# A change to a kernel

A Trainium2 kernel in raw Bass. Each change is traced through the code before it is run; then its result is given, and at the end why.

## The inputs

From the reference program:

~~~python
D_MODEL = 1024
BATCH = 1
SEQ = 256
DEPTH = 2
RMS_EPS = 1e-6
CONV_WIDTH = 4
N_BRANCH = 3
LRU_WIDTH = 1024
LRU_BLOCKS = 16
LRU_BLOCK_DIM = LRU_WIDTH // LRU_BLOCKS
LRU_C = 8.0
GDN_HEADS = 8
GDN_DK = 128
GDN_DV = 128
GDN_QK_WIDTH = GDN_HEADS * GDN_DK
GDN_V_WIDTH = GDN_HEADS * GDN_DV
GDN_CHUNK = 64
RWKV_HEADS = 16
RWKV_HD = 64
RWKV_WIDTH = RWKV_HEADS * RWKV_HD
RWKV_DECAY_RANK = 64
RWKV_ICLR_RANK = 64
RWKV_GATE_RANK = 128
RWKV_GN_EPS = 64e-5
RWKV_SIZES = (RWKV_WIDTH, RWKV_WIDTH, RWKV_WIDTH, RWKV_DECAY_RANK, RWKV_ICLR_RANK, RWKV_GATE_RANK)
RWKV_IN_WIDTH = sum(RWKV_SIZES)
RWKV_OFFSETS = tuple(sum(RWKV_SIZES[:i + 1]) for i in range(len(RWKV_SIZES) - 1))
IN_SIZES = (LRU_WIDTH, LRU_WIDTH, 2 * GDN_QK_WIDTH + GDN_V_WIDTH, GDN_V_WIDTH, GDN_HEADS, GDN_HEADS, RWKV_IN_WIDTH, N_BRANCH * D_MODEL)
IN_WIDTH = sum(IN_SIZES)
IN_OFFSETS = tuple(sum(IN_SIZES[:i + 1]) for i in range(len(IN_SIZES) - 1))
PEER_HEADS = 8
PEER_NKEYS = 128
~~~

The reference program's inputs, by name, type and shape:

~~~text
x: float32 [1, 256, 1024]
norm_mix_w: float32 [2, 1024]
norm_ffn_w: float32 [2, 1024]
final_norm_w: float32 [1024]
w_in: float32 [2, 1024, 12560]
lru_conv_w: float32 [2, 4, 1024]
lru_conv_b: float32 [2, 1024]
lru_w_a: float32 [2, 16, 64, 64]
lru_b_a: float32 [2, 1024]
lru_w_x: float32 [2, 16, 64, 64]
lru_b_x: float32 [2, 1024]
lru_lambda: float32 [2, 1024]
gdn_conv_w: float32 [2, 4, 3072]
gdn_a_log: float32 [2, 8]
gdn_dt_bias: float32 [2, 8]
gdn_norm_w: float32 [2, 128]
rwkv_mu: float32 [2, 3328]
rwkv_w0: float32 [2, 1024]
rwkv_w_up: float32 [2, 64, 1024]
rwkv_a0: float32 [2, 1024]
rwkv_a_up: float32 [2, 64, 1024]
rwkv_g_up: float32 [2, 128, 1024]
rwkv_k_k: float32 [2, 1024]
rwkv_k_a: float32 [2, 1024]
rwkv_r_k: float32 [2, 16, 64]
rwkv_lnx_w: float32 [2, 1024]
rwkv_lnx_b: float32 [2, 1024]
merge_b: float32 [2, 3072]
p_lru: float32 [2, 1024, 1024]
p_gdn: float32 [2, 1024, 1024]
p_rwkv: float32 [2, 1024, 1024]
w_out: float32 [2, 1024, 1024]
peer_wq: float32 [2, 1024, 2048]
peer_keys: float32 [2, 8, 2, 128, 128]
peer_u: float32 [2, 16384, 1024]
peer_v: float32 [2, 16384, 1024]
~~~

## The kernel

This version passes the check below. Parts that the changes do not touch are left out, as marked.

~~~python
import math
from contextlib import ExitStack
import concourse.bass as bass
from concourse import mybir
F32 = mybir.dt.float32
U32 = mybir.dt.uint32
F32R = mybir.dt.float32r
ALU = mybir.AluOpType
ACT = mybir.ActivationFunctionType
AX = mybir.AxisListType
P = 128
T = 256
D = 1024
KT = D // P
# ... lines 15 to 20 left out
CH = 64
# ... lines 22 to 25 left out
NK = 128
# ... lines 27 to 31 left out
CONST_COLS = [("ident", P), ("ones", P), ("blk64", P), ("upto", P), ("after", P), ("gmask", 2 * P),
              ("restart", T), ("iota", P)]
class Steps:
    def __init__(self, sem, book, name, looped):
        self.sem, self.book, self.name, self.looped, self.n = sem, book, name, looped, 0
    def per(self):
        return self.book.get((self.name, "per"), 1)
    def prime(self, engine):
        engine.sem_inc(self.sem, self.per())
    def begin(self):
        self.n = 0
    def one(self, label=None):
        self.n += 1
        if label:
            self.book[self.name, label] = self.n
        return 1
    def end(self):
        self.book[self.name, "per"] = self.n
    def index(self, label):
        assert self.book.get("first") or (self.name, label) in self.book, (self.name, label)
        return self.book.get((self.name, label), 1)
    def at(self, label, i=0):
        return (i + 1) * self.per() + self.index(label) if self.looped else self.index(label)
    def before(self, label, i):
        return i * self.per() + self.index(label)
    def now(self, i=0):
        assert self.n > 0
        return (i + 1) * self.per() + self.n if self.looped else self.n
# ... lines 60 to 63 left out
def _program(nc, ctx, A, out, book):
# ... lines 65 to 69 left out
    def lsem(name):
        s = sem(name)
        cleared.append(s)
        return s
    def steps(name, looped=False):
        return Steps(lsem(name), book, name, looped)
    h = sb("h", [P, KT, T])
    made_of_shapes = sb("made_of_shapes", [P, sum(n for _, n in CONST_COLS)])
    def const(name, **kw):
        at = sum(n for other, n in CONST_COLS[:[x for x, _ in CONST_COLS].index(name)])
        v = made_of_shapes[:, at:at + dict(CONST_COLS)[name]]
# ... lines 81 to 85 left out
    after = const("after")
# ... lines 87 to 99 left out
    banks = [ctx.enter_context(nc.psum_tensor(f"bank{i}", [P, 512], F32)) for i in range(8)]
# ... lines 101 to 120 left out
    with nc.Block() as block:
        @block.sync
        def _(sp):
            sp.dma_start(h[:], A["x"]).then_inc(load_x, 16)
            sp.dma_start(made_of_shapes[:], A["consts"]).then_inc(load_x, 16)
            sp.dma_start(norm_w[:], A["norms"]).then_inc(load_x, 16)
            sp.wait_ge(load_x, 48)
    def rmsnorm(tag, w, dst, ahead=None):
# ... lines 129 to 133 left out
        scaled = lambda engine, ks: engine.tensor_tensor(dst[:, ks], hw[:, ks], rs.unsqueeze(1).to_broadcast([P, ks.stop - ks.start, T]), ALU.mult)
        with nc.Block() as block:
# ... lines 136 to 158 left out
            def _(a):
                for k in range(KT // 2, KT, 2):
                    a.activation(sq[:, k:k + 2], h[:, k:k + 2], ACT.Square).then_inc(S.sem, S.one(f"sq{k}"))
                for k in range(KT):
                    a.activation(hw[:, k], h[:, k], ACT.Copy, scale=w[:, k:k + 1]).then_inc(S.sem, S.one("hw"))
# ... lines 164 to 171 left out
    def project(te, ps, slot, x=None, ks=range(KT)):
# ... lines 173 to 176 left out
    class Split:
        PRIME = 4
        def __init__(self, name):
            self.high, self.low, self.used = (lsem(f"{name}_{x}") for x in ("w_high", "w_low", "w_used"))
        def cols(self, half):
            return slice(half * KT * P // 2, (half + 1) * KT * P // 2)
        def round(self, a, raw, n, parity, halves=(0, 1)):
            for half in halves:
                a.wait_ge(self.used, 2 * n + half + 1)
                a.activation(f32r(w_parts[:, 0, parity, self.cols(half)]), raw[:, self.cols(half)], ACT.Copy).then_inc(self.high, 1)
        def rest(self, v, raw, n, parity, halves=(0, 1)):
            for half in halves:
                v.wait_ge(self.high, 2 * n + half + 1)
                v.tensor_tensor(f32r(w_parts[:, 1, parity, self.cols(half)]), raw[:, self.cols(half)],
                                w_parts[:, 0, parity, self.cols(half)], ALU.subtract).then_inc(self.low, 1)
        def free(self, sp, n):
            sp.wait_ge(self.low, 2 * n + 2)
        def project(self, te, ps, n, parity, part, x_parts=x_parts):
# ... lines 195 to 204 left out
        def done(self, engine, n):
            engine.wait_ge(self.used, self.PRIME + 2 * n + 2)
        def skip(self, engine, sem, n, tiles, prime=0):
            engine.wait_ge(sem, prime + 2 * n)
            engine.sem_inc(sem, 2 * tiles)
# ... lines 210 to 231 left out
    class Lru:
# ... lines 233 to 255 left out
        def scalar(self, a, tile):
# ... lines 257 to 275 left out
            a.activation(ya, ya, ACT.Gelu_apprx_tanh).then_inc(S.sem, S.one("gelu"))
# ... lines 277 to 287 left out
        def vector(self, v, tile):
# ... lines 289 to 314 left out
            v.wait_ge(S.sem, S.at("gelu"))
            v.tensor_tensor(ya, ya, rr, ALU.mult).then_inc(V.sem, V.one("ya"))
            v.wait_ge(V.sem, V.now())
    halves = (slice(0, CH), slice(CH, P))
    passed, passed_act = lsem("rwB_passed"), lsem("rwB_passed_act")
    def invert64_pe(te, E, S, V, G, i, NLM, T_, TT, X, bX, bY, bYT, fill, whole=False):
        view = lambda b: b[:, 0:4 * CH].rearrange("p (m c) -> p m c", m=4)
        def blocks(out, left, right):
            for m in range(4):
                for rows in halves:
# ... lines 325 to 341 left out
    def invert64_act(a, E, S, i, X, bX, fill):
        for lev in range(1, N_LEVELS):
            a.wait_ge(E.sem, E.at(f"inv{lev}X", i))
            a.activation(X, bX[:, 0:4 * CH].rearrange("p (m c) -> p m c", m=4), ACT.Copy).then_inc(S.sem, S.one(f"inv{lev}X"))
            fill(lev)
    def invert64_vec(v, E, V, i, T_, TT, bY, bYT, fill, whole=None):
        view = lambda b: b[:, 0:4 * CH].rearrange("p (m c) -> p m c", m=4)
        for lev in range(1, N_LEVELS):
# ... lines 350 to 354 left out
            if last and whole is not None:
                for rows in halves:
# ... lines 357 to 360 left out
    gdn_params, lru_params = lsem("gd_params"), lsem("lru_params")
# ... lines 362 to 379 left out
    gdn_loaded = [lsem(f"gd_tile{s}") for s in range(4)]
    gdn_loaded_g = [lsem(f"gdG_tile{s}") for s in range(4)]
    merge_loaded = [lsem(f"mg_tile{s}") for s in range(4)]
    merge_loaded_out = [lsem(f"wo_tile{s}") for s in range(4)]
# ... lines 384 to 391 left out
    rwkv_loaded = [lsem(f"rw_tile{s}") for s in range(4)]
    rwkv_loaded_f = [lsem(f"rwF_tile{s}") for s in range(5)]
    rwkv_loaded_lora = lsem("rw_lora_tiles")
# ... lines 395 to 406 left out
    def rwkv_phase(l):
# ... lines 408 to 412 left out
        x_high, x_low = lsem("rw_x_high"), lsem("rw_x_low")
# ... lines 414 to 418 left out
        pload = lsem("rw_params")
# ... lines 420 to 452 left out
        with nc.Block() as block:
            @block.sync
            def _(sp):
# ... lines 456 to 464 left out
                with sp.Fori(1, NI) as i:
# ... lines 466 to 488 left out
            def pe_piece(te, i, j, first=False):
                s, part = divmod(j, 4)
                if part == 0:
                    if s == 2:
                        te.wait_ge(VA.sem, VA.at("shift0", i))
                    elif not first:
# ... lines 495 to 517 left out
            def vec_decays(v, i):
# ... lines 519 to 521 left out
                v.tensor_tensor(cm, cs, sg, ALU.subtract).then_inc(VA.sem, VA.one("cm"))
# ... lines 523 to 536 left out
            def vec_roots(v, i, half):
                at = slice(half * P, half * P + P)
# ... lines 539 to 577 left out
            def act_round(a, i, *whats, halves=(0, 1)):
                for what in whats:
                    s = "rkv".find(what)
                    a.wait_ge(loaded[s] if s >= 0 else loaded_f[int(what[1])], 16 * i + 16)
                    W.round(a, ring[:, s if s >= 0 else F_SLOT + int(what[1])], tile(what, i), parity(what), halves)
            def vec_rest(v, i, what, halves=(0, 1)):
                s = "rkv".find(what)
                W.rest(v, ring[:, s if s >= 0 else F_SLOT + int(what[1])], tile(what, i), parity(what), halves)
            def act_side(a, i, n):
# ... lines 587 to 590 left out
                if n == 0:
                    a.activation(ya[:, i], f_bank[n], ACT.Copy).then_inc(SF.sem, SF.one("f0"))
# ... lines 593 to 605 left out
            def act_piece(a, i, s):
# ... lines 607 to 610 left out
                a.activation(Z[:, s, :], ps_in[s], ACT.Copy, scale=col(i, "om_" + "rkv"[s])).then_inc(SA.sem, SA.one(f"z{s}"))
# ... lines 612 to 717 left out
            def _(te):
# ... lines 719 to 728 left out
                te.wait_ge(x_low, 2)
                for j in range(10):
                    pe_piece(te, 0, j, first=True)
                pe_sums(te, 0)
                for j in range(10, 12):
                    pe_piece(te, 0, j, first=True)
# ... lines 735 to 737 left out
                with te.Fori(0, NI - 1) as i:
                    pe_body(te, i, True)
                pe_body(te, NI - 1, False)
            def act_body(a, i, more):
# ... lines 742 to 763 left out
                a.activation(BK, b5[:, :].rearrange("p (m c) -> p m c", m=4), ACT.Copy).then_inc(S.sem, S.one("BK"))
# ... lines 765 to 767 left out
                a.activation(Vt, vps, ACT.Copy).then_inc(S.sem, S.one("Vt"))
                a.wait_ge(V.sem, V.before("y2", i))
                a.activation(gt, b6[:, T:2 * T], ACT.Copy).then_inc(S.sem, S.one("gate"))
# ... lines 771 to 774 left out
                a.activation(T_, b5[:, 0:4 * CH].rearrange("p (m c) -> p m c", m=4), ACT.Copy).then_inc(S.sem, S.one("invT"))
                a.wait_ge(E.sem, E.at("AV", i))
                a.activation(AVO, b6[:, :].rearrange("p (m c) -> p m c", m=4), ACT.Copy).then_inc(S.sem, S.one("AVO"))
                act_side(a, i, 1)
                invert64_act(a, E, S, i, X, b2, fill)
                for q in range(T // CH):
# ... lines 781 to 783 left out
                    rows = halves[q % 2]
                    a.activation(Um[rows], b7[rows, 0:P], ACT.Copy).then_inc(S.sem, S.one(f"U{q}"))
# ... lines 786 to 804 left out
            def _(a):
                for k in range(0, KT, KT // 2):
                    a.activation(f32r(x_parts[:, 0, k:k + KT // 2]), xn[:, k:k + KT // 2], ACT.Copy).then_inc(x_high, 1)
                act_round(a, 0, "r", "k")
                a.wait_ge(V0.sem, V0.at("made"))
                lora = lambda s: a.activation((WA, SG)[s], banks[2 + s][:, 0:T], ACT.Copy, scale=lom[:, s:s + 1])
# ... lines 811 to 824 left out
                act_round(a, 0, "v", halves=(0,))
                act_piece(a, 0, 0)
                act_decays(a, 0)
                act_round(a, 0, "v", halves=(1,))
# ... lines 829 to 833 left out
                with a.Fori(0, NI - 1) as i:
                    act_body(a, i, True)
                act_body(a, NI - 1, False)
            def vec_body(v, i, more):
# ... lines 838 to 883 left out
                for q in range(T // CH):
                    b, hf = divmod(q, 2)
                    rows = halves[hf]
# ... lines 887 to 943 left out
            def _(v):
                for n, k in enumerate(range(0, KT, KT // 2)):
                    v.wait_ge(x_high, n + 1)
                    v.tensor_tensor(f32r(x_parts[:, 1, k:k + KT // 2]), xn[:, k:k + KT // 2], x_parts[:, 0, k:k + KT // 2], ALU.subtract)\
                        .then_inc(x_low, 1)
# ... lines 949 to 975 left out
                for half in range(2):
                    vec_roots(v, 0, half)
# ... lines 978 to 982 left out
                with v.Fori(0, NI - 1) as i:
# ... lines 984 to 993 left out
            def _(g):
                G.prime(g)
                with g.Fori(0, NI) as i:
                    pool_body(g, i)
    def gdn_phase(l):
# ... lines 999 to 1034 left out
        with nc.Block() as block:
            @block.sync
            def _(sp):
# ... lines 1038 to 1040 left out
                with sp.Fori(1, NI) as i:
# ... lines 1042 to 1060 left out
            def pe_piece(te, i, s, parts=range(4), first=False):
                for part in parts:
                    if part == 0:
# ... lines 1064 to 1066 left out
                        elif not first:
# ... lines 1068 to 1088 left out
            def act_piece(a, i, s):
# ... lines 1090 to 1093 left out
                if s < 6:
                    w3 = par[:, 2 * i + s % 2, 4 * (s // 2) + 3:4 * (s // 2) + 4]
                    a.activation(Z[:, s, :], ps_a[s], ACT.Copy, scale=w3).then_inc(SA.sem, SA.one(f"z{s}"))
                else:
                    a.activation(Z[:, s, :], ps_a[s], ACT.Copy).then_inc(SA.sem, SA.one(f"z{s}"))
# ... lines 1099 to 1108 left out
            def pe_body(te, i, more):
# ... lines 1110 to 1152 left out
                for q in range(4):
                    for rows in halves:
# ... lines 1155 to 1210 left out
            def _(te):
# ... lines 1212 to 1220 left out
                pe_piece(te, 0, 0, first=True)
                pe_piece(te, 0, 1, first=True)
                lru.tensor(te)
                for s in range(2, 8):
                    pe_piece(te, 0, s, first=True)
# ... lines 1226 to 1231 left out
                with te.Fori(0, NI - 1) as i:
                    pe_body(te, i, True)
                pe_body(te, NI - 1, False)
            def act_body(a, i, more):
# ... lines 1236 to 1252 left out
                for q in range(4):
                    a.activation(Vt[:, q], four(b7)[:, q], ACT.Copy, scale=st[:, 1, q:q + 1]).then_inc(S.sem, S.one("Vt"))
                a.wait_ge(E.sem, E.at("kT", i))
                for q in range(4):
                    a.activation(Kt[:, q], four(b6)[:, q], ACT.Copy, scale=st[:, 3, q:q + 1]).then_inc(S.sem, S.one("Kt"))
                fill(0)
                a.wait_ge(E.sem, E.at("T0", i))
                a.activation(T_, b4[:, 0:4 * CH].rearrange("p (m c) -> p m c", m=4), ACT.Copy).then_inc(S.sem, S.one("invT"))
                invert64_act(a, E, S, i, X, b5, fill)
                a.wait_ge(E.sem, E.at("inv6X", i))
                a.activation(X[64:128], b5[64:128, 0:4 * CH].rearrange("p (m c) -> p m c", m=4), ACT.Copy).then_inc(S.sem, S.one("inv6X"))
# ... lines 1264 to 1266 left out
                a.activation(Us, two(b6), ACT.Copy).then_inc(S.sem, S.one("U0"))
                a.wait_ge(E.sem, E.at("S", i))
                a.activation(St, two(b4), ACT.Copy).then_inc(S.sem, S.one("S"))
                a.wait_ge(E.sem, E.at("O0", i))
                a.activation(O[:, 0], two(b7), ACT.Copy).then_inc(S.sem, S.one("O0"))
                fill(7)
                a.wait_ge(E.sem, E.at("U1", i))
                a.activation(Us, two(b6), ACT.Copy).then_inc(S.sem, S.one("U1"))
                a.wait_ge(E.sem, E.at("O1", i))
                a.activation(O[:, 1], two(b2), ACT.Copy).then_inc(S.sem, S.one("O1"))
# ... lines 1277 to 1282 left out
            def _(a):
                a.wait_ge(pload, 64)
                a.wait_ge(E0.sem, E0.at("ab"))
                a.activation(ab, b2[:, 0:32].rearrange("p (b j) -> p b j", b=NB), ACT.Copy).then_inc(S0.sem, S0.one("ab"))
# ... lines 1287 to 1298 left out
                a.activation(GA[:, 2], b3[:, 0:16], ACT.Copy).then_inc(S0.sem, S0.one())
                a.activation(GA[:, 3], b3[:, 16:32], ACT.Exp).then_inc(S0.sem, S0.one("erev"))
                with a.Fori(0, NI - 1) as i:
                    act_body(a, i, True)
                act_body(a, NI - 1, False)
            def vec_body(v, i, more):
# ... lines 1305 to 1325 left out
                for q in range(4):
                    v.tensor_scalar(DT[:, q], four(b4)[:, q], st[:, 2, q:q + 1], 0.0, ALU.subtract, ALU.min)\
# ... lines 1328 to 1346 left out
                for rows in halves:
# ... lines 1348 to 1389 left out
            def _(v):
# ... lines 1391 to 1410 left out
                with v.Fori(0, NI - 1) as i:
# ... lines 1412 to 1414 left out
            def _(g):
                G.prime(g)
                with g.Fori(0, NI) as i:
                    G.begin()
                    g.wait_ge(V.sem, V.at("NLT1", i))
                    for lev in range(1, N_LEVELS):
                        for rows in halves:
# ... lines 1422 to 1426 left out
    def merge_phase(l):
        V, V2, S = steps("mg_vec"), steps("wo_vec"), steps("mg_act")
        E, V0 = steps("mg_pe"), steps("mg0_vec")
        y_high, y_low = lsem("mg_y_high"), lsem("mg_y_low")
# ... lines 1431 to 1436 left out
        with nc.Block() as block:
# ... lines 1438 to 1470 left out
                W.round(a, ring[:, slot(n)], n, n % 2)
            def vec_rest(v, n):
                W.rest(v, ring[:, slot(n)], n, n % 2)
            @block.scalar
            def _(a):
                for n in range(2):
                    a.activation(f32r(x_parts[:, 0, some(n)]), yb[:, some(n)], ACT.Copy).then_inc(y_high, 1)
                for n in range(2):
                    act_round(a, n)
                for s in range(KT):
                    if s >= 2:
                        act_round(a, s)
                    a.wait_ge(V.sem, V.at(f"m{s}"))
                    a.activation(f32r(merged_parts[:, 0, s]), merged[:, s], ACT.Copy).then_inc(S.sem, S.one(f"high{s}"))
                for n in range(KT, NT):
                    act_round(a, n)
            @block.vector
            def _(v):
                for n in range(2):
                    v.wait_ge(y_high, n + 1)
                    v.tensor_tensor(f32r(x_parts[:, 1, some(n)]), yb[:, some(n)], x_parts[:, 0, some(n)], ALU.subtract).then_inc(y_low, 1)
                vec_rest(v, 0)
                v.tensor_tensor(zg[:, 0], zg[:, 0], zg[:, 2], ALU.add).then_inc(V0.sem, V0.one("sum"))
                v.wait_ge(V0.sem, V0.at("sum"))
                for s in range(KT):
                    if s < PLAIN:
                        v.wait_ge(E.sem, E.at(f"z{s}"))
                    else:
                        W.done(v, s - PLAIN)
                    v.tensor_tensor(zg[:, 1, s], zg[:, 1, s], banks[s % 4][:, 0:T], ALU.mult).then_inc(V.sem, V.one(f"t{s}"))
                    v.wait_ge(V.sem, V.now())
                    v.tensor_tensor(merged[:, s], zg[:, 0, s], zg[:, 1, s], ALU.add).then_inc(V.sem, V.one(f"m{s}"))
                    if s:
                        vec_rest(v, s)
                    v.wait_ge(S.sem, S.at(f"high{s}"))
                    v.tensor_tensor(f32r(merged_parts[:, 1, s]), merged[:, s], merged_parts[:, 0, s], ALU.subtract)\
                        .then_inc(V.sem, V.one(f"low{s}"))
                for s in range(KT):
                    if s + KT < NT:
                        vec_rest(v, s + KT)
                    W.done(v, KT - PLAIN + s)
                    v.tensor_tensor(h[:, s], h[:, s], banks[4 + s % 4][:, 0:T], ALU.add).then_inc(V2.sem, V2.one(f"h{s}"))
                v.wait_ge(V2.sem, V2.at("h7"))
    PQ = Region(PEER)
    scores = PQ(NB, 2 * PH, NK)
    GATES = arena[:, :].rearrange("p (j t) -> p j t", t=T)
    EARLY, KEPT, EARLY_FIRST = 16, 16, 4
    FIRST_EARLY = NK - EARLY
    early_in = [lsem(f"tu_in{s}") for s in range(8)]
    kept_in = [lsem(f"gu_in{s}") for s in range(2)]
    u_in = [lsem(f"ex_u_in{s}") for s in range(2)]
    v_in = [lsem(f"ex_v_in{s}") for s in range(2)]
    def kept_tile(sp, l, j2, n):
        sp.dma_start(u_ring[:, n], A["u"][l, j2 + n]).then_inc(kept_in[n], 16)
    def v_tile(sp, l, j, s):
        sp.dma_start(v_raw[:, s], A["v"][l, j]).then_inc(v_in[s], 16)
    def groups_of(engine, n, scale, per, one):
        with engine.Fori(0, n - 1) as i:
            for r in range(per):
# ... lines 1530 to 1535 stand in the diff
    query_region = Region(PQ.at_)
    query_keys = query_region(NQ, NK)
    query_region.at_ = max(query_region.at_, BRANCH + (2 * KT + 1) * T + 1)
    query_more = query_region(NQ - 8, KT * P)
    def query_tile(t):
        return ring[:, t] if t < 8 else query_more[:, t - 8]
    def query_first_loads(sp, l):
        sp.dma_start(query_keys, A["keys"][l]).then_inc(query_loaded_keys, 16)
        for t in range(NQ):
            sp.dma_start(query_tile(t), A["w_query"][l, t]).then_inc(query_loaded[t], 16)
    def peer_topk_phase(l):
        V, S, E = steps("tk_vec"), steps("tk_act"), steps("tk_pe")
        SQ, EQ = steps("pq_act", True), steps("pq_pe", True)
        SU, EU = steps("tu_act"), steps("tu_pe")
        r_ = Region(query_region.at_)
        q = r_(2, P)
        NS, HALF = 2 * PH, TOPK // 2
        ROWS = TOPK + 1
        left = r_(NS, NK)
        top, topi, topf = r_(NS, TOPK), r_(NS, TOPK, dt=U32), r_(NS, TOPK)
        cand, cand_left = r_(PH, ROWS * HALF), r_(PH, ROWS * HALF)
        best, pos = r_(PH, TOPK), r_(PH, TOPK, dt=U32)
        rowi, coli = r_(PH * TOPK, dt=U32), r_(PH * TOPK, dt=U32)
        row, col, rank0, second = (r_(PH * TOPK) for _ in range(4))
        eq = left.rearrange("p s k -> p (s k)").rearrange("p (x a) -> p x a", a=TOPK)
        out_e1, out_e2, out_gate = ([r_(PH, TOPK) for _ in range(NB)] for _ in range(3))
        gsum, dummy = r_(PH), r_(1)
        assert r_.at_ <= FIRST_EARLY * T
        WORST = -3.0e38
        side = lambda x, q: x.rearrange("p (h s) k -> p h s k", s=2)[:, :, q]
        flat = lambda x: x.rearrange("p h k -> p (h k)")
        with nc.Block() as block:
            @block.vector
            def _(v):
                def settled():
                    v.wait_ge(V.sem, V.now())
                    v.memset(dummy, 0.0).then_inc(V.sem, V.one())
                def best16(n, x, x_left, vals, idx):
                    settled()
                    for k in range(n):
                        v.max(vals[:, k, 0:HALF], x[:, k]).then_inc(V.sem, V.one())
                    settled()
                    for k in range(n):
                        v.max_index(idx[:, k, 0:HALF], vals[:, k, 0:HALF], x[:, k]).then_inc(V.sem, V.one())
                        v.match_replace(x_left[:, k], vals[:, k, 0:HALF], x[:, k], WORST).then_inc(V.sem, V.one())
                    settled()
                    for k in range(n):
                        v.max(vals[:, k, HALF:TOPK], x_left[:, k]).then_inc(V.sem, V.one())
                    settled()
                    for k in range(n):
                        v.max_index(idx[:, k, HALF:TOPK], vals[:, k, HALF:TOPK], x_left[:, k]).then_inc(V.sem, V.one())
                    v.wait_ge(V.sem, V.now())
                v.memset(dummy, 0.0).then_inc(V.sem, V.one())
                for i in range(NB):
                    e1, e2, gate = out_e1[i], out_e2[i], out_gate[i]
                    for g in range(4) if i == 0 else (3,):
                        some = slice(4 * g if i == 0 else 0, 4 * g + 4)
                        v.wait_ge(SQ.sem, SQ.at(f"s{g}", i))
                        best16(some.stop - some.start, scores[:, i, some], left[:, some], top[:, some], topi[:, some])
# ... lines 1595 to 1602 left out
                    v.tensor_tensor(gate, best, best[:, :, 0:1].to_broadcast([P, PH, TOPK]), ALU.subtract).then_inc(V.sem, V.one(f"e{i}"))
# ... lines 1604 to 1613 left out
                    for q, (dst, rank) in enumerate(((e1, rank0), (e2, col))):
# ... lines 1615 to 1623 left out
                        v.tensor_reduce(flat(dst), eq, AX.X, ALU.add).then_inc(V.sem, V.one(f"key{q}_{i}"))
# ... lines 1625 to 1641 left out
            def _(a):
# ... lines 1643 to 1648 left out
                def slots_out(i):
                    for n in range(3):
                        a.wait_ge(E.sem, E.at(f"t{n}_{i}"))
                        a.activation(slot_cols[n][:, i * P:(i + 1) * P], banks[4 + n][:, 0:P], ACT.Copy).then_inc(S.sem, S.one(f"c{n}_{i}"))
                SQ.prime(a)
                with a.Fori(0, NB) as b:
                    SQ.begin()
                    for t in range(NQ):
                        a.wait_ge(EQ.sem, EQ.at(f"q{t}", b))
                        a.activation(q[:, t % 2], banks[t % 2][:, 0:P], ACT.Copy).then_inc(SQ.sem, SQ.one(f"q{t}"))
                        if t % 4 == 3:
                            a.wait_ge(EQ.sem, EQ.at(f"s{t}", b))
                            g = t // 4
                            a.activation(scores[:, b, 4 * g:4 * g + 4], banks[2 + g % 2][:, :].rearrange("p (n k) -> p n k", n=4), ACT.Copy)\
# ... lines 1663 to 1675 left out
            def _(te):
# ... lines 1677 to 1685 left out
                with te.Fori(0, NB) as b:
                    EQ.begin()
                    for t in range(NQ):
                        te.wait_ge(query_loaded[t], 16)
                        te.wait_ge(SQ.sem, SQ.at(f"q{t - 2}", b) if t > 1 else SQ.before(f"q{NQ - 2 + t}", b))
                        for k in range(KT):
                            mm = te.matmul(banks[t % 2][:, 0:P], query_tile(t)[:, k * P:(k + 1) * P], xf[:, k, bass.ds(b * P, P)],
# ... lines 1693 to 1698 left out
                def early(m):
                    te.wait_ge(early_in[m % 8], 16 * (m // 8) + 16)
                    te.wait_ge(*((SQ.sem, SQ.at(("q14", "q15", "s2", "s3")[m], NB - 1)) if m < 4 else (SU.sem, SU.at(f"h{m - 4}"))))
                    for k in range(KT):
                        mm = te.matmul(banks[m % 4][:, 0:T], ring[:, m % 8, k * P:(k + 1) * P], xf[:, k], start=(k == 0), stop=(k == KT - 1))
                    mm.then_inc(EU.sem, EU.one(f"u{m}"))
                for i in range(NB):
                    for m in (range(EARLY_FIRST), range(EARLY_FIRST, EARLY))[i]:
                        early(m)
# ... lines 1708 to 1712 left out
    def peer_gate_phase(l):
        NG = T // 4
        FIRST = 4
        rows_vec, cols_vec, cols_act, made, moved, scaled, tile_done, tile_out = [lsem("gt_" + n) for n in (
# ... lines 1717 to 1719 left out
        last = lambda i, r, ahead: isinstance(i, int) and 8 * i + r + ahead >= NG
# ... lines 1721 to 1724 left out
        with nc.Block() as block:
            @block.vector
            def _(v):
# ... lines 1728 to 1742 left out
                groups_of(v, NG // 8, 1, 8, group)
                v.wait_ge(scaled, FIRST + NG)
            @block.tensor
            def _(te):
                def group(i, r):
                    te.wait_ge(cols_act, FIRST + 32 * i + 4 * r + 4)
                    te.wait_ge(rows_vec, FIRST + 8 * i + r + 1)
                    te.wait_ge(scaled, FIRST + 8 * i + r - 3)
                    for u in range(4):
                        mm = te.matmul(by_key(r)[:, :, u], rows(r)[:, u], cols(r)[:, u], start=True, stop=True)
                    mm.then_inc(made, 1)
                    n = r // 4
                    if r % 4 == 0:
                        te.wait_ge(kept_in[n], 16 * i + 16)
                        te.wait_ge(tile_out, FIRST + 2 * i + n - 1)
                    for k in range(2 * (r % 4), 2 * (r % 4) + 2):
                        mm = te.matmul(banks[4 + n][:, 0:T], u_ring[:, n, k * P:(k + 1) * P], xf[:, k], start=(k == 0), stop=(k == KT - 1))
                    if r % 4 == 3:
                        mm.then_inc(tile_done, 1)
                for x in (made, tile_done):
                    te.sem_inc(x, FIRST)
                te.wait_ge(scaled, FIRST)
                te.wait_ge(tile_out, FIRST)
                groups_of(te, NG // 8, 1, 8, group)
            @block.scalar
            def _(a_):
                def weigh(i, r):
                    a_.wait_ge(cols_vec, FIRST + 8 * i + r + 1)
                    for u in range(4):
                        a_.activation(cols(r)[:, u], cols(r)[:, u], ACT.Copy, scale=slotg[:, bass.ds(32 * i + 4 * r + u, 1)]).then_inc(cols_act, 1)
                def group(i, r):
                    if not last(i, r, 2):
                        weigh(i, r + 2)
                    a_.wait_ge(made, FIRST + 8 * i + r + 1)
                    a_.activation(GATES[:, 0:FIRST_EARLY, tokens(i, r)], by_key(r)[:, 0:FIRST_EARLY], ACT.Copy).then_inc(moved, 1)
                    if r % 4 == 3:
                        n = r // 4
                        a_.wait_ge(tile_done, FIRST + 2 * i + n + 1)
                        a_.activation(kept[:, bass.ds(2 * i + n, 1)], banks[4 + n][:, 0:T].unsqueeze(1), ACT.Gelu_apprx_tanh).then_inc(tile_out, 1)
                for x in (cols_act, moved, tile_out):
                    a_.sem_inc(x, FIRST)
                a_.wait_ge(made, FIRST)
                weigh(0, 0)
                weigh(0, 1)
                groups_of(a_, NG // 8, 1, 8, group)
                a_.wait_ge(moved, FIRST + NG)
                a_.wait_ge(tile_out, FIRST + KEPT)
            @block.sync
            def _(sp):
                sp.wait_ge(made, FIRST)
                v_tile(sp, l, 0, 0)
                v_tile(sp, l, 1, 1)
                with sp.Fori(1, KEPT // 2) as i:
                    for n in range(2):
                        sp.wait_ge(tile_done, FIRST + 2 * i + n - 1)
                        kept_tile(sp, l, 2 * i, n)
    def peer_expert_phase(l):
        FIRST = 4
        UJ = 4
        NA, NE, NU = KEPT, EARLY, NK - KEPT - EARLY
# ... lines 1803 to 1809 stand in the diff
        v_hi, v_lo = [v_parts[:, s, 0] for s in range(2)], [v_parts[:, s, 1] for s in range(2)]
        act = (slot1, slot2)
        ybanks = banks[4:8]
        y_out = arena[:, 0:4 * H].rearrange("p (n c) -> p n c", n=4)
        base = {"kept": 0, "early": NA, "new": NA + NE}
        column = {"kept": 0, "early": FIRST_EARLY, "new": KEPT}
        half = lambda n: slice(n * H, (n + 1) * H)
# ... lines 1817 to 1822 stand in the diff
                def value(kind, a, r):
                    sp.wait_ge(v_low, FIRST + 2 * (base[kind] + a + r) - 2)
                    v_tile(sp, l, column[kind] + a + r, r % 2)
                def key(a, r):
                    sp.dma_start(u_raw[:, r % 2], A["u"][l, KEPT + a + r]).then_inc(u_in[r % 2], 16)
                def kept_step(a, r):
                    if not (isinstance(a, int) and a + r < 2):
                        value("kept", a, r)
                def new_step(a, r):
                    value("new", a, r)
# ... lines 1833 to 1846 stand in the diff
            def _(te):
                def product(ps, w_hi, w_lo, x_hi, x_lo, start, stop, **kw):
                    te.matmul(ps, f32r(w_hi), f32r(x_hi), start=start, stop=False, **kw)
                    te.matmul(ps, f32r(w_hi), f32r(x_lo), start=False, stop=False, **kw)
                    return te.matmul(ps, f32r(w_lo), f32r(x_hi), start=False, stop=stop, **kw)
                def with_u(a, r):
                    for k in range(KT):
                        if k % (KT // 2) == 0:
                            te.wait_ge(u_low, FIRST + 2 * (a + r) + 1 + k // (KT // 2))
                        cols = slice(k * P, (k + 1) * P)
                        mm = product(banks[r % 4][:, 0:T], u_hi[:, cols], u_lo[:, cols], xhigh[:, k], xlow[:, k], k == 0, k == KT - 1)
                        if (k + 1) % (KT // 2) == 0:
                            mm.then_inc(hidden, 1)
                def with_v(kind, a, r):
                    s, p = r % 2, base[kind] + a + r
                    te.wait_ge(a_low, FIRST + p + 1)
                    for dh in range(2):
                        te.wait_ge(v_low, FIRST + 2 * p + 1 + dh)
# ... lines 1865 to 1873 stand in the diff
                def new_step(a, r):
                    if not ends(a, r, 2):
                        with_u(a, r + 2)
# ... lines 1877 to 1888 stand in the diff
                    te.wait_ge(out_vec, dh + 1)
                    te.wait_ge(out_act, dh + 1)
                    for d in range(KT // 2 * dh, KT // 2 * (dh + 1)):
                        for b in range(NB):
                            mm = te.transpose(banks[d // 2][:, (d % 2) * T + b * P:(d % 2) * T + (b + 1) * P],
                                              y_out[:, 2 * dh + b, (d % (KT // 2)) * P:(d % (KT // 2) + 1) * P], ident)
                        if d % 2:
                            mm.then_inc(turned, 1)
            @block.scalar
            def _(a_):
                def high_u(a, r):
                    a_.wait_ge(u_in[r % 2], 8 * a + 16 * (r // 2) + 16)
# ... lines 1901 to 1910 stand in the diff
                    p, s = base[kind] + a + r, r % 2
                    a_.wait_ge(mixed, FIRST + 2 * p - 2)
# ... lines 1913 to 1921 stand in the diff
                    if isinstance(a, int) and a + r >= NE - 2:
                        high_u(0, a + r - (NE - 2))
                def new_step(a, r):
                    a_.wait_ge(hidden, FIRST + 2 * (a + r) + 2)
                    a_.wait_ge(a_low, FIRST + NA + NE + a + r - 1)
                    a_.activation(act[r % 2], banks[r % 4][:, 0:T], ACT.Gelu_apprx_tanh).then_inc(gelu, 1)
                    if not ends(a, r, 2):
                        high_u(a, r + 2)
# ... lines 1930 to 1943 stand in the diff
                    a_.wait_ge(mixed, FIRST + 2 * NK - 1 + dh)
                    a_.activation(y_out[:, 2 * dh + 1], ybanks[2 * dh + 1][:, :], ACT.Copy).then_inc(out_act, 1)
            @block.vector
            def _(v):
                def low_u(a, r):
# ... lines 1949 to 1956 stand in the diff
                def low_act(kind, a, r):
                    s = r % 2
                    v.wait_ge(a_high, FIRST + base[kind] + a + r + 1)
                    v.tensor_tensor(f32r(act_low[:, s]), act[s] if kind != "early" else GATES[:, of(FIRST_EARLY + a, r)].rearrange("p j t -> p (j t)"),
                                    act_high[:, s], ALU.subtract).then_inc(a_low, 1)
# ... lines 1962 to 1969 stand in the diff
                    if isinstance(a, int) and a + r >= NE - 2:
                        low_u(0, a + r - (NE - 2))
                def new_step(a, r):
                    v.wait_ge(gelu, FIRST + a + r + 1)
                    v.tensor_tensor(act[r % 2].unsqueeze(1), act[r % 2].unsqueeze(1), GATES[:, of(KEPT + a, r)], ALU.mult).then_inc(gated, 1)
                    if not ends(a, r, 2):
                        low_u(a, r + 2)
                    low_act("new", a, r)
# ... lines 1978 to 1989 stand in the diff
                    v.wait_ge(mixed, FIRST + 2 * NK - 1 + dh)
                    v.tensor_copy(y_out[:, 2 * dh], ybanks[2 * dh][:, :]).then_inc(out_vec, 1)
                for n, y in enumerate(banks[0:KT // 2]):
                    v.wait_ge(turned, n + 1)
                    v.tensor_tensor(h[:, 2 * n:2 * n + 2], h[:, 2 * n:2 * n + 2], y[:, :].rearrange("p (d t) -> p d t", d=2), ALU.add)\
                        .then_inc(added, 1)
                v.wait_ge(added, KT // 2)
    final = Steps(sem("final_out"), book, "final", False)
    with nc.Fori(0, L) as l:
        with nc.sbuf_tensor("zg", [P, 3, KT, T], F32) as zg, nc.sbuf_tensor("ring", [P, 8, KT * P], F32) as ring, \
                nc.sbuf_tensor("made_of_shapes64", [P, 9, CH], F32) as consts64:
            ident64, rmask64, lmask64 = consts64[:, 0], consts64[:, 1:3], consts64[:, 3:9]
            rmsnorm("mixnorm", norm_w[:, 2 * l], xn, lambda sp: rwkv_first_tiles(sp, l))
            rwkv_phase(l)
            gdn_phase(l)
            merge_phase(l)
        peer_at = -(-nc.sbuf_base // 32) * 32
        with nc.sbuf_tensor("peer_area", [P, 62 * 256], F32):
            def place(name, at, *shape):
                assert at + 4 * math.prod(shape) <= 62 * 1024
                return nc.alloc_sbuf_tensor_at(name, [P, *shape], F32, offset=peer_at + at)
            xf, xlow = place("xf", 0, KT, T), place("xlow", 0, KT, T)
            xhigh, u_ring = place("xhigh", 8192, KT, T), place("u_ring", 8192, 2, KT * P)
            slots = place("slots", 16384, 2, T)
            slot1, slot2 = slots[:, 0], slots[:, 1]
            slotg = place("slot_gate", 18432, T)[:, :]
            slot_cols = (slot1, slot2, slotg)
            ring = place("ring2", 19456, 8, KT * P)
            oh1, oh2a = place("onehot_rows", 19456, 16, NK), place("onehot_cols", 27648, 8, NK)
            v_parts = place("v_parts", 18432, 2, 2, KT * P)
            v_raw = place("v_raw", 34816, 2, KT * P)
            kept = place("kept", 43008, KEPT, T)
            u_raw, u_parts = place("u_raw", 43008, 2, KT * P), place("u_parts", 51200, 2, KT * P)
            act_high, act_low = place("act_high", 59392, 2, T), place("act_low", 61440, 2, T)
            oh2b = place("onehot_cols2", 59392, 8, NK)
            rmsnorm("ffnnorm", norm_w[:, 2 * l + 1], xf[:, :], lambda sp: query_first_loads(sp, l))
            peer_topk_phase(l)
            peer_gate_phase(l)
            peer_expert_phase(l)
        with nc.Block() as block:
            @block.sync
            def _(sp):
                for s in cleared:
                    sp.sem_clear(s)
    del cleared[:]
    rmsnorm("outnorm", norm_w[:, 2 * L], xn)
    with nc.Block() as block:
        @block.sync
        def _(sp):
            sp.dma_start(out, xn).then_inc(final.sem, 16)
            sp.wait_ge(final.sem, 16)
def constants():
    import numpy as np
    s, t = np.arange(P)[:, None], np.arange(P)[None, :]
    same = s // CH == t // CH
    c = {"ident": s == t, "ones": s >= 0 * t, "blk64": same, "upto": s <= t, "after": s > t,
         "gmask": np.stack([s < t, s <= t], 1),
         "restart": np.broadcast_to(np.arange(T) % CH != 0, (P, T)), "iota": t + 0 * s}
    return np.concatenate([c[name].astype(np.float32).reshape(P, n) for name, n in CONST_COLS], 1)
# ... lines 2049 to 2065 left out
    at = 0
# ... lines 2067 to 2111 left out
def kernel(**inputs):
# ... lines 2113 to 2116 left out
    book = {"first": True}
    for _ in range(2):
        nc = bacc.Bacc("TRN2", target_bir_lowering=False, num_devices=1)
        A = {k: nc.dram_tensor("in_" + k, a.shape, mybir.dt.from_np(a.dtype), kind="ExternalInput").ap()
             for k, a in arrays.items()}
        out = nc.dram_tensor("out_y", (P, KT, T), F32, kind="ExternalOutput").ap()
        build(nc, A, out, book)
        book.pop("first", None)
# ... lines 2125 to 2127 left out
~~~

## The check

Each version is built for the chip and then run in the instruction-level simulator with its race detector on. The run must end, and the outputs must be finite and agree with the reference within bounds. A version can fail by a data race, a semaphore race, a deadlock, NaN or inf, wrong values, a read of memory that it has not written, or a refusal by the build. The simulator fills memory that was never written with NaN and refuses most reads of bytes that still belong to an earlier tile.

## Change 1, to the kernel above

~~~diff
--- before.py
+++ after.py
@@ -1530,6 +1530,12 @@
                 one(scale * i, r)
         for r in range(per):
             one(scale * (n - 1), r)
+    def groups_from(engine, n, per, one):
+        for r in range(per):
+            one(0, r)
+        with engine.Fori(1, n) as i:
+            for r in range(per):
+                one(per * i, r)
     NQ = 2 * PH
     query_loaded = [lsem(f"pq_tile{t}") for t in range(NQ)]
     query_loaded_keys = lsem("pq_keys")
@@ -1803,7 +1809,7 @@
         H = KT * P // 2
         names = ("u_high", "u_low", "v_high", "v_low", "hidden", "gelu", "gated", "a_high", "a_low", "mixed")
         u_high, u_low, v_high, v_low, hidden, gelu, gated, a_high, a_low, mixed = [lsem("ex_" + n) for n in names]
-        opened, closed, added = lsem("ex_opened"), lsem("ex_closed"), lsem("ex_added")
+        added = lsem("ex_added")
         x_high, x_low = lsem("ex_x_high"), lsem("ex_x_low")
         out_vec, out_act, turned = lsem("ex_out_vec"), lsem("ex_out_act"), lsem("ex_turned")
         u_hi, u_lo = u_parts[:, 0], u_parts[:, 1]
@@ -1817,6 +1823,8 @@
         ends = lambda a, r, ahead: isinstance(a, int) and a + r + ahead >= NU
         def of(a, r):
             return bass.ds(a + r, 1)
+        first = lambda kind, a, r: kind == "kept" and isinstance(a, int) and a + r == 0
+        NX = KT // UJ
         with nc.Block() as block:
             @block.sync
             def _(sp):
@@ -1833,14 +1841,12 @@
                     if not ends(a, r, 2):
                         sp.wait_ge(u_low, FIRST + 2 * (a + r) + 2)
                         key(a, r + 2)
+                groups_from(sp, NA // UJ - 1, UJ, kept_step)
                 for r in range(UJ):
-                    kept_step(0, r)
-                with sp.Fori(1, NA // UJ) as i:
-                    for r in range(UJ):
-                        kept_step(UJ * i, r)
-                sp.wait_ge(gated, FIRST + NA)
-                key(0, 0)
-                key(0, 1)
+                    kept_step(NA - UJ, r)
+                    if r % 2 == 0:
+                        sp.wait_ge(gated, FIRST + NA - UJ)
+                        key(0, r // 2)
                 groups_of(sp, NE // UJ, UJ, UJ, lambda a, r: value("early", a, r))
                 groups_of(sp, NU // UJ, UJ, UJ, new_step)
             @block.tensor
@@ -1865,9 +1871,11 @@
                         for b in range(NB):
                             tok = slice(b * P, (b + 1) * P)
                             mm = product(ybanks[2 * dh + b][:, :], act_high[:, s, tok], act_low[:, s, tok],
-                                         v_hi[s][:, half(dh)], v_lo[s][:, half(dh)], False, False, skip_group_check=True)
+                                         v_hi[s][:, half(dh)], v_lo[s][:, half(dh)], first(kind, a, r), False, skip_group_check=True)
                         mm.then_inc(mixed, 1)
                 def early_step(a, r):
+                    if isinstance(a, int) and a + r == NE - 2:
+                        te.wait_ge(x_low, KT)
                     if isinstance(a, int) and a + r >= NE - 2:
                         with_u(0, a + r - (NE - 2))
                     with_v("early", a, r)
@@ -1877,12 +1885,7 @@
                     with_v("new", a, r)
                 te.sem_inc(hidden, FIRST)
                 te.sem_inc(mixed, FIRST)
-                te.wait_ge(opened, 1)
-                for y in ybanks:
-                    mm = te.matmul(y[:, :], f32r(act_low[:, 0, 0:P]), f32r(act_low[:, :]), start=True, stop=False, skip_group_check=True)
-                mm.then_inc(closed, 1)
-                groups_of(te, NA // UJ, UJ, UJ, lambda a, r: with_v("kept", a, r))
-                te.wait_ge(x_low, 1)
+                groups_from(te, NA // UJ, UJ, lambda a, r: with_v("kept", a, r))
                 groups_of(te, NE // UJ, UJ, UJ, early_step)
                 groups_of(te, NU // UJ, UJ, UJ, new_step)
                 for dh in range(2):
@@ -1901,10 +1904,10 @@
                     for n in range(2):
                         a_.wait_ge(hidden, FIRST + 2 * (a + r) + n - 1)
                         a_.activation(f32r(u_hi[:, half(n)]), u_raw[:, r % 2, half(n)], ACT.Copy).then_inc(u_high, 1)
-                def high_v(kind, a, r):
+                def high_v(kind, a, r, halves=range(2)):
                     p = base[kind] + a + r
                     a_.wait_ge(v_in[r % 2], 8 * (base[kind] + a) + 16 * (r // 2) + 16)
-                    for n in range(2):
+                    for n in halves:
                         a_.wait_ge(mixed, FIRST + 2 * p + n - 3)
                         a_.activation(f32r(v_hi[r % 2][:, half(n)]), v_raw[:, r % 2, half(n)], ACT.Copy).then_inc(v_high, 1)
                 def high_act(kind, a, r):
@@ -1913,9 +1916,17 @@
                     a_.activation(f32r(act_high[:, s]), act[s] if kind != "early" else GATES[:, of(FIRST_EARLY + a, r)].rearrange("p j t -> p (j t)"), ACT.Copy)\
                         .then_inc(a_high, 1)
                 def kept_step(a, r):
+                    at = 1 if first("kept", a, r) else 0
+                    high_v("kept", a, r, range(at))
                     a_.wait_ge(gated, FIRST + a + r + 1)
                     high_act("kept", a, r)
-                    high_v("kept", a, r)
+                    high_v("kept", a, r, range(at, 2))
+                def high_x(a, r):
+                    a_.activation(f32r(xhigh[:, of(a, r)]), xf[:, of(a, r)], ACT.Copy).then_inc(x_high, 1)
+                def split_step(a, r):
+                    high_act("early", a, r)
+                    high_v("early", a, r)
+                    high_x(a, r)
                 def early_step(a, r):
                     high_act("early", a, r)
                     high_v("early", a, r)
@@ -1930,14 +1941,15 @@
                     a_.wait_ge(gated, FIRST + NA + a + r + 1)
                     high_act("new", a, r)
                     high_v("new", a, r)
-                for x in (u_high, v_high, gelu, a_high):
+                for x in (u_high, v_high, gelu, a_high, x_high):
                     a_.sem_inc(x, FIRST)
                 a_.wait_ge(mixed, FIRST)
                 a_.wait_ge(hidden, FIRST)
-                a_.wait_ge(closed, 1)
-                groups_of(a_, NA // UJ, UJ, UJ, kept_step)
-                a_.activation(f32r(xhigh[:, :]), xf[:, :], ACT.Copy).then_inc(x_high, 1)
-                groups_of(a_, NE // UJ, UJ, UJ, early_step)
+                groups_from(a_, NA // UJ, UJ, kept_step)
+                groups_from(a_, NX, UJ, split_step)
+                for a in range(KT, NE, UJ):
+                    for r in range(UJ):
+                        early_step(a, r)
                 groups_of(a_, NU // UJ, UJ, UJ, new_step)
                 a_.wait_ge(gated, FIRST + NA + NU)
                 for dh in range(2):
@@ -1949,8 +1961,8 @@
                     for n in range(2):
                         v.wait_ge(u_high, FIRST + 2 * (a + r) + n + 1)
                         v.tensor_tensor(f32r(u_lo[:, half(n)]), u_raw[:, r % 2, half(n)], u_hi[:, half(n)], ALU.subtract).then_inc(u_low, 1)
-                def low_v(kind, a, r):
-                    for n in range(2):
+                def low_v(kind, a, r, halves=range(2)):
+                    for n in halves:
                         v.wait_ge(v_high, FIRST + 2 * (base[kind] + a + r) + n + 1)
                         v.tensor_tensor(f32r(v_lo[r % 2][:, half(n)]), v_raw[:, r % 2, half(n)], v_hi[r % 2][:, half(n)], ALU.subtract)\
                             .then_inc(v_low, 1)
@@ -1962,8 +1974,17 @@
                 def kept_step(a, r):
                     v.wait_ge(a_low, FIRST + a + r - 1)
                     v.tensor_tensor(act[r % 2].unsqueeze(1), kept[:, of(a, r)], GATES[:, of(a, r)], ALU.mult).then_inc(gated, 1)
+                    at = 1 if first("kept", a, r) else 0
+                    low_v("kept", a, r, range(at))
                     low_act("kept", a, r)
-                    low_v("kept", a, r)
+                    low_v("kept", a, r, range(at, 2))
+                def low_x(a, r):
+                    v.wait_ge(x_high, FIRST + a + r + 1)
+                    v.tensor_tensor(f32r(xlow[:, of(a, r)]), xf[:, of(a, r)], xhigh[:, of(a, r)], ALU.subtract).then_inc(x_low, 1)
+                def split_step(a, r):
+                    low_act("early", a, r)
+                    low_v("early", a, r)
+                    low_x(a, r)
                 def early_step(a, r):
                     low_act("early", a, r)
                     low_v("early", a, r)
@@ -1978,12 +1999,11 @@
                     low_v("new", a, r)
                 for x in (u_low, v_low, gated, a_low):
                     v.sem_inc(x, FIRST)
-                v.tensor_scalar(f32r(act_low[:, :]), made_of_shapes[:, 0:2 * T].rearrange("p (x c) -> p x c", x=2), 0.0, None, ALU.mult).then_inc(opened, 1)
-                v.wait_ge(closed, 1)
-                groups_of(v, NA // UJ, UJ, UJ, kept_step)
-                v.wait_ge(x_high, 1)
-                v.tensor_tensor(f32r(xlow[:, :]), xf[:, :], xhigh[:, :], ALU.subtract).then_inc(x_low, 1)
-                groups_of(v, NE // UJ, UJ, UJ, early_step)
+                groups_from(v, NA // UJ, UJ, kept_step)
+                groups_from(v, NX, UJ, split_step)
+                for a in range(KT, NE, UJ):
+                    for r in range(UJ):
+                        early_step(a, r)
                 groups_of(v, NU // UJ, UJ, UJ, new_step)
                 for dh in range(2):
                     v.wait_ge(gated, FIRST + NA + NU)
~~~

### Trace

1. The diff, in order:
- `groups_from` runs trip 0 with integer `a=0`, then `Fori(1, n)`.
- `opened` and `closed` go.
- `first` and `NX = KT // UJ` = 2 arrive.
- Sync: kept loads are regrouped. `key(0, 0)` and `key(0, 1)` move into the last kept group behind `gated >= FIRST + NA - UJ`.
- Tensor: the zero matmul over banks 4 to 7 goes. `first(kind, a, r)` becomes `start`. The `x_low` wait becomes `KT`, at early step 14.
- Scalar: `high_v` takes halves, step 0 is reordered, `x_high` gains a prime, and `xhigh` is written per tile in `split_step`.
- Vector: the same for `low_v` and `xlow`, and the write to `act_low` from `made_of_shapes` goes.

2. Trip counts. Sync: `groups_from(sp, 3, 4, ...)` gives a = 0, then 4 and 8, and the added loop gives 12 to 15, so 16 tiles. The guard `a + r < 2` skips tiles 0 and 1, which the gate phase already loads with `v_tile`. Tensor, scalar and vector: n = 4 gives 0, 4, 8, 12. Early on scalar and vector: `groups_from(.., 2, ..)` gives 0 to 7, and `range(8, 16, 4)` gives 8 to 15, so 16 steps. With a = 8 the test `a + r >= 14` is false for 8 to 11. With a = 12 it fires at r = 2 and 3, calling `high_u(0, 0)` and `high_u(0, 1)` once each. Counts agree.

3. Can the removed zeroing leave stale PSUM in the sums? At kept step 0 `a` is the integer 0, so `first` is true. In `product` only the first matmul takes `start`; the other two are False. The calls at dh, b = 0,0; 0,1; 1,0; 1,1 hit banks 4, 5, 6, 7 once each, 512 columns on 128 partitions. The Trainium skill (PSUM page) says a `first_mm` matmul clears the bits of its bank and quadrants and overwrites; later ones add where the bit is set. Each bank is fully covered by its one opening matmul. In `Fori(1, 4)` `a` is an expression and `kind == "kept"` no longer suffices, so `first` is False; early and new have another kind. No second clear occurs.

4. Does the first real matmul have its operands without `opened`? `with_v` waits `a_low >= 4 + 1` and `v_low >= 4 + 1 + dh`. The vector primes both with 4. For dh = 0, `v_low` 5 means half 0 of tile 0, and `a_low` 5 means `act_low[:, 0]` is written. `act_high` precedes it through `a_high`. Every byte of `act_low` that is read is written by `low_act` first: slot 0 at step 0, slot 1 at step 1.

5. Does the new order in step 0 block? Scalar: `v_in[0] >= 16`, `mixed >= 4 - 3 = 1`, half 0 gives `v_high` = 5. Then `gated >= 5`. Vector: `a_low >= 3` met by its prime, product gives `gated` 5, `low_v(range(1))` waits `v_high >= 5`, gives `v_low` 5, then waits `a_high >= 5`. Scalar `high_act` waits `mixed >= 2`, gives it, then half 1 gives `v_high` 6. Vector gives `v_low` 6. Counts keep order, so half 1 is never mistaken for half 0.

6. For other kept steps `range(0)` still executes the `v_in` wait before `gated`. At tile p the load needs `v_low >= 4 + 2p - 2`, that is both halves of tile p-2. Those depend on scalar steps up to p-2, already issued. At tile 14 sync sits first behind `gated >= 16`, met when the vector has done products 0 to 11. Product 11 needs `a_low >= 14`, which is low_act 9, and the vector's earlier steps up to tile 10. None needs tiles 12 or later. No cycle there.

7. Does the early `key` overwrite live `kept`? `kept` begins at 43008 with 1024 bytes a tile. `u_raw` spans 43008 to 51200, which is kept tiles 0 to 7: slot 0 covers 0 to 3, slot 1 covers 4 to 7. `gated` 16 is prime 4 plus 12 products, so tiles 0 to 11 have been read. The remaining tiles 12 to 15 start at 55296. The keys land clear of them.

8. `u_parts` starts at 51200, over kept 8 to 15. Its first writer is `high_u(0, 0)` at early step 14, after the scalar has waited `gated >= 20`. `u_lo` comes later still, after `u_high`.

9. `xlow` shares offset 0 with `xf`, so splitting into tiles raises a question: can `xlow[:, k]` destroy an `xf` tile not yet copied? `high_x` reads `xf[:, k]` and increments `x_high` to 4 + k + 1; `low_x` waits exactly that and writes only tile k. The vector's read and write are the same bytes element for element. Scalar reads tile k+1, 1024 bytes on. `xhigh` at 8192 covers `u_ring`, whose last reader was in the gate phase; tensor's `tile_done` there is followed by scalar's `tile_out` and its final wait.

10. Prime of `x_high`: scalar adds 4, and k = 0 waits 5, k = 7 waits 12; eight increments reach 12. `x_low` has no prime and tensor waits `KT` = 8, met only after all eight subtractions, k = 7 at early step 7. Tensor's test needs an integer `a`: `groups_of(te, 4, ...)` runs the last group with a = 12, so 14 is met before the first `with_u(0, 0)`. Scalar and vector never wait there for a tensor product past step 7, so it is reachable. Shapes: `of` gives `[P, 1, T]` on all operands.

11. Reuse of `v_parts`: tile p, half n waits `mixed >= 4 + 2p + n - 3`, which is half n of p-2. Reuse of `act_high` waits `4 + 2p - 2`, both halves of p-2; `act_low` follows through `a_high`. Neither rested on `closed`. The waits removed with it ordered only the zero matmul against the first writes of `act_low`, and that matmul is gone. Primes for `mixed` and `hidden` are still awaited by scalar. `gated`, `a_low`, `v_low` are primed and raised by the vector alone, so no threshold can be met by a different engine's increment.

12. Weighing: no fault stands. The riskiest new access is the key load into `u_raw` while kept products are unfinished, closed by `sp.wait_ge(gated, FIRST + NA - UJ)` against tiles 0 to 7; next is the in-place `xlow` write, closed by `v.wait_ge(x_high, FIRST + a + r + 1)`. The forecast is that the version passes.

Verdict before the run: it passes the check (chance of passing: 90 in 100).

### Result

The version passed the check. It also gave the right result on a Trainium2 chip.

## Why change 1 passed

A near version deadlocked:

~~~text
DeadlockException: Deadlock detected!
simulate(): machine quiescent with 14 timeline(s) still parked — deadlock:
  Core 0: ACT waits for PE, PE waits for DVE, DVE waits for ACT.
  The program has branches, so an instruction said to be still to come may never run.
  Core 0: ACT is stuck at I-9031 (Activation, kernel.py:1915): ex_mixed (Sem239) is 36 and must be >= 38. PE I-8113 (EventSemaphore, just before kernel.py:1855) adds 4 on each pass of its loop, and PE is stuck in that loop at I-8283; 48 more instructions would add to 
~~~

From that version to this one:

~~~diff
--- before.py
+++ after.py
@@ -1875,4 +1875,6 @@
                         mm.then_inc(mixed, 1)
                 def early_step(a, r):
+                    if isinstance(a, int) and a + r == NE - 2:
+                        te.wait_ge(x_low, KT)
                     if isinstance(a, int) and a + r >= NE - 2:
                         with_u(0, a + r - (NE - 2))
@@ -1885,5 +1887,4 @@
                 te.sem_inc(mixed, FIRST)
                 groups_from(te, NA // UJ, UJ, lambda a, r: with_v("kept", a, r))
-                te.wait_ge(x_low, KT)
                 groups_of(te, NE // UJ, UJ, UJ, early_step)
                 groups_of(te, NU // UJ, UJ, UJ, new_step)
~~~

The easiest place to break was the tensor engine's wait for the split input. `xhigh` and `xlow` are now made one tile per early step, and the scalar engine paces those steps with `a_.wait_ge(mixed, FIRST + 2 * p - 2)`. Once the kept products are done, the tensor engine raises `mixed` for those waits only by running those steps' products.

The near version put `te.wait_ge(x_low, KT)` before all early steps. The sixteen kept products bring `mixed` to 4 + 32 = 36, the value in the message. The scalar wait for 38 is p = 18, early step 2. Only `high_x` 0 and 1 were issued, so `x_low` can reach at most 2 of 8. The vector engine likely waits at step 2 for `a_high` 23. The message names the ACT, PE, DVE cycle but prints only ACT's wait; the PE wait is the moved line, since nothing else differs between the two versions and this one ends.

In this version the wait stands under `a + r == NE - 2`, before `with_u(0, 0)`, the first reader of both halves. The tensor engine has by then issued early products 0 to 13. The last split, step 7 (p = 23), needs `mixed` 48, given by early product 5, so the wait is met. The rule comes from the code: a wait may not precede work on which its own increments depend. The message, with `mixed` stopped at 36, fits the failing placement, and the pass after moving that one wait confirms it.

The trace in hindsight. Step 10 decided it: it placed the wait at early step 14 and asked whether the eight splits need a later tensor product. They need none past early step 5, within its bound of step 7.

Step 6 is false in "At tile 14 sync sits first behind `gated >= 16`". `r % 2 == 0` holds at r = 0, so the wait follows tile 12's load and tile 13 is the first load behind it. The conclusion stands: product 11 needs `a_low` 14, which is low_act 9, and no tile past 12.

The pass supports the closures on the bank-opening `start`, the key load over `kept` and the in-place `xlow`. Step 9's end and step 11's statement on `closed` recount correctly.

To carry over. When a bulk preparation is spread over loop steps, check that the consumer's wait for the whole count stands after the consumer's own increments that let those steps proceed, and still before its first read.
